# A change to a kernel

A Trainium2 kernel in raw Bass. Each change is traced through the code before it is run; then its result is given, and at the end why.

## The inputs

From the reference program:

~~~python
D_MODEL = 1024
BATCH = 1
SEQ = 256
DEPTH = 2
CTX_LEN = 256
GRID_W = 64
N_HEADS = 8
HEAD_DIM = 64
ATT_W = N_HEADS * HEAD_DIM
WIN_ROWS = 8
WIN_COLS = 16
HY_W = 512
HY_ORDER = 2
HY_SHORT = 3
HY_EMB = 33
HY_BANDS = (HY_EMB - 1) // 2
HY_FILT = 64
HY_DECAY_TARGET = 1e-2
HY_FAST_PCT = 0.3
HY_SLOW_PCT = 1.5
HY_MAX_DECAY = math.log(HY_DECAY_TARGET) / HY_FAST_PCT
HY_MIN_DECAY = math.log(HY_DECAY_TARGET) / HY_SLOW_PCT
HY_DECAY_SHIFT = 0.05
PROJ_W = 3 * ATT_W + 3 * HY_W + 2 * D_MODEL
D_FF = 2816
N_EXPERTS = 8
TOP_K = 2
N_DENSE = (DEPTH + 1) // 2
N_MOE = DEPTH // 2
N_MOD = 6
EPS = 1e-6
kernel_name = "hybrid_na_hyena_moe_dit_block"
_drawn_inputs = setup_inputs
def setup_inputs(seed: int = 0) -> dict:
    key = jax.random.key(seed)
    ks = jax.random.split(key, 32)
    f32 = jnp.float32
    def nrm(k, shape, s):
        return s * jax.random.normal(k, shape, f32)
    D = D_MODEL
    return {
        'x': nrm(ks[0], (BATCH, SEQ, D), 1.0),
        'c': nrm(ks[1], (BATCH, D), 1.0),
        'ctx': nrm(ks[2], (BATCH, CTX_LEN, D), 1.0),
        'c_ctx': nrm(ks[3], (D,), 1.0),
        'w_mod': nrm(ks[4], (DEPTH, D, N_MOD * D), 0.5 * D ** -0.5),
        'b_mod': nrm(ks[5], (DEPTH, N_MOD * D), 0.02),
        'norm1_g': 1.0 + nrm(ks[6], (DEPTH, D), 0.02),
        'norm2_g': 1.0 + nrm(ks[7], (DEPTH, D), 0.02),
        'w_in': nrm(ks[8], (DEPTH, D, PROJ_W), D ** -0.5),
        'rpb': nrm(ks[9], (DEPTH, N_HEADS, 2 * WIN_ROWS - 1, 2 * WIN_COLS - 1), 0.1),
        'hy_conv_w': nrm(ks[10], (DEPTH, HY_SHORT, 3 * HY_W), HY_SHORT ** -0.5),
        'hy_conv_b': nrm(ks[11], (DEPTH, 3 * HY_W), 0.02),
        'hy_w1': nrm(ks[12], (DEPTH, HY_EMB, HY_FILT), HY_EMB ** -0.5),
        'hy_b1': nrm(ks[13], (DEPTH, HY_FILT), 0.1),
        'hy_w2': nrm(ks[14], (DEPTH, HY_FILT, HY_FILT), HY_FILT ** -0.5),
        'hy_b2': nrm(ks[15], (DEPTH, HY_FILT), 0.1),
        'hy_w3': nrm(ks[16], (DEPTH, HY_FILT, HY_ORDER * HY_W), 0.05 * HY_FILT ** -0.5),
        'hy_freq': 1.0 + nrm(ks[17], (DEPTH, 2, HY_FILT), 0.02),
        'hy_bias': nrm(ks[18], (DEPTH, HY_ORDER, HY_W), 0.5),
        'w_pa': nrm(ks[19], (DEPTH, ATT_W, D), ATT_W ** -0.5),
        'w_pb': nrm(ks[20], (DEPTH, HY_W, D), HY_W ** -0.5),
        'w_o': nrm(ks[21], (DEPTH, D, D), D ** -0.5),
        'ffn_w1': nrm(ks[22], (N_DENSE, D, D_FF), D ** -0.5),
        'ffn_w3': nrm(ks[23], (N_DENSE, D, D_FF), D ** -0.5),
        'ffn_w2': nrm(ks[24], (N_DENSE, D_FF, D), D_FF ** -0.5),
        'moe_router': nrm(ks[25], (N_MOE, D, N_EXPERTS), D ** -0.5),
        'moe_w1': nrm(ks[26], (N_MOE, N_EXPERTS, D, D_FF), D ** -0.5),
        'moe_w3': nrm(ks[27], (N_MOE, N_EXPERTS, D, D_FF), D ** -0.5),
        'moe_w2': nrm(ks[28], (N_MOE, N_EXPERTS, D_FF, D), D_FF ** -0.5),
        'final_g': 1.0 + nrm(ks[29], (D,), 0.02),
    }
def setup_inputs(seed=0):
    import zlib
    import numpy as np
    out = dict(_drawn_inputs(seed))
    spreads = {}
    factors = {'norm1_g': 6.966,
     'norm2_g': 15.917,
     'rpb': 48.185,
     'hy_conv_b': 8.0,
     'hy_b1': 3.435,
     'hy_b2': 2.899,
     'hy_freq': 8.0,
     'final_g': 8.87}
    for name, (base, spread) in spreads.items():
        noise = np.random.default_rng([zlib.crc32(name.encode()), seed]).standard_normal(out[name].shape)
        drawn = base * np.exp(spread * noise) if base else spread * noise
        out[name] = __import__('jax').numpy.asarray(drawn.astype(out[name].dtype))
    for name, factor in factors.items():
        out[name] = (out[name] * factor).astype(out[name].dtype)
    return out
~~~

## The kernel

This version passes the check below. Parts that the changes do not touch are left out, as marked.

~~~python
import math
from contextlib import ExitStack
import numpy as np
import concourse.bass as bass
from concourse import mybir
F32 = mybir.dt.float32
R32 = mybir.dt.float32r
U32 = mybir.dt.uint32
ALU = mybir.AluOpType
ACT = mybir.ActivationFunctionType
AX = mybir.AxisListType.X
P = 128
D = 1024
DK = D // P
L = 256
TOK = 2 * L
PROJ = 5120
ATT_W, HY_W = 512, 512
OFF_U, OFF_GA, OFF_GB = 1536, 3072, 4096
HEADS, HD = 8, 64
GRID, WIN = 64, 16
# ... lines 22 to 25 left out
BLK = 256
NB = FF // BLK
NFFT = 384
BINS = 96
EPS = 1e-6
SCALE = HD ** -0.5
NEG = -1e30
# ... lines 33 to 42 stand in the diff
NU = len(ORDER)
POS = {u: j for j, u in enumerate(ORDER)}
def slot_before(j, slots):
    return j - slots if j >= slots else max(q for q in range(NU) if q % slots == j % slots) - NU
# ... lines 47 to 53 stand in the diff
            base[l][name] = n
            n += count
    return base, n
def build(nc, t, out):
    base, n_units = unit_bases()
    top = ExitStack()
    with top:
        def sem(name):
            return top.enter_context(nc.semaphore(name))
        def sb(stack, name, shape, dt=F32):
            return stack.enter_context(nc.sbuf_tensor(name, shape, dt))
        X = sb(top, "x_residual", [P, DK, TOK])
        ident = sb(top, "ident", [P, P])
        flip = sb(top, "flip", [P, P])
        ones = sb(top, "ones", [P, P])
# ... lines 69 to 85 stand in the diff
        sq = sb(top, "squares", [P, 2, TOK])
        router = sb(top, "router", [P, DK, NE])
        RTH = sb(top, "router_hi", [P, DK, NE], R32)
        RTL = sb(top, "router_lo", [P, DK, NE], R32)
        PS = top.enter_context(nc.psum_tensor("psum", [P, 8, 512], F32))
        st = ExitStack()
# ... lines 92 to 104 stand in the diff
        hy = ExitStack()
        spec = sb(hy, "filter_spectra", [BINS, 2, 5, HY_W])
# ... lines 107 to 112 stand in the diff
        fw1 = sb(fl, "filter_w1", [33, 64])
        fw2 = sb(fl, "filter_w2", [64, 64])
        fb = sb(fl, "filter_vectors", [64, 4])
# ... lines 116 to 121 stand in the diff
        Y = sb(cv, "product_spectrum", [BINS, 4, HY_W])
        pt = sb(cv, "product_terms", [BINS, 2, HY_W])
        zt = sb(cv, "conv_sum", [P, 4, L])
        cv.close()
# ... lines 126 to 131 left out
        bias = sb(at, "att_bias", [P, HEADS, 6 * GRID])
# ... lines 133 to 154 left out
        EH = sb(mo, "expert_hi", [P, SPLIT, 2048], R32)
# ... lines 156 to 166 left out
        GL = sb(mo, "gathered_lo", [P, DK, P], R32)
# ... lines 168 to 172 left out
        TL = sb(mo, "midT_lo", [P, 2, P], R32)
# ... lines 174 to 185 left out
        tri = sb(mo, "before", [P, P])
        iot = sb(mo, "iota", [P, L])
        mo.close()
        consts_in = sem("consts_in")
        x_in = sem("x_in")
        filt_in = sem("filt_in")
        bias_in = sem("bias_in")
        raw_in = [sem("raw_in0"), sem("raw_in1")]
        hi_done = sem("hi_done")
        lo_done = sem("lo_done")
# ... lines 196 to 207 stand in the diff
        y_t, y_vt, y_d, y_y, y_i, y_z = (sem("y_" + s) for s in ("t", "vt", "d", "y", "i", "z"))
        y_hi, y_lo = sem("y_hi"), sem("y_lo")
        a_s, a_sc, a_ex, a_t, a_pt, a_o = (sem("a_" + s) for s in ("s", "sc", "ex", "t", "pt", "o"))
        a_on, a_ot, a_hi, a_lo = (sem("a_" + s) for s in ("on", "ot", "hi", "lo"))
        a_flip, a_bias = sem("a_flip"), sem("a_bias")
        m_sig, m_sum, m_hi, m_lo = (sem("m_" + s) for s in ("sig", "sum", "hi", "lo"))
        up_silu, up_mid, up_hi, up_lo = (sem("up_" + s) for s in ("silu", "mid", "hi", "lo"))
# ... lines 215 to 226 left out
        evb, n = [{}, {}], 0
# ... lines 228 to 234 left out
        items_before = [0, 16, 32, 48, 56]
        block = top.enter_context(nc.Block())
        @block.sync
        def _(sp):
            def load(u, s, dst, src):
                sp.dma_start(dst, src).then_inc(raw_in[s], 16)
            def free(u):
                if not isinstance(u, int) or u >= 2:
                    sp.wait_ge(lo_done, u - 1)
            def std(w, col):
# ... lines 245 to 260 stand in the diff
                with sp.Fori(0, QKV_U // 2) as i:
                    for s in range(2):
                        free(b["qkv"] + 2 * i + s)
                        load(0, s, raw_std(s), std(t["w_in"][l], (2 * i + s) * BLK))
# ... lines 265 to 275 left out
                if l == 0:
                    with sp.Fori(0, NB) as i:
                        for s, w in enumerate(("ffn_w1", "ffn_w3")):
                            free(b["up"] + 2 * i + s)
# ... lines 280 to 285 stand in the diff
                                 .rearrange("(k p) c -> p k c", p=P))
            sp.wait_ge(lo_done, n_units)
            sp.wait_ge(unit_done, n_units)
            def experts(g):
                with sp.Fori(0, NE) as e:
                    E0 = g * NE + e
                    for j, (kind, b) in enumerate(ORDER):
                        sp.wait_ge(e_lo, NU + NU * E0 + slot_before(j, RAW) + 1)
                        dst = eraw[:, j % RAW, :]
                        if kind < 2:
                            w = t["moe_w1"] if kind == 0 else t["moe_w3"]
                            src = w[bass.ds(e * D, D), b * BLK:(b + 1) * BLK].rearrange("(k p) c -> p k c", p=P)
                            dst = dst.rearrange("p (k c) -> p k c", k=DK)
                        else:
                            src = t["moe_w2"][bass.ds(e * FF + b * BLK, BLK), :].rearrange("(k p) c -> p k c", p=P)
                            dst = dst.rearrange("p (k c) -> p k c", k=2)
                        sp.dma_start(dst, src).then_inc(e_in[j % RAW], 16)
            experts(0)
            sp.wait_ge(flag_ready, 1)
            with sp.If(sp.value_load(overi[0:1, 0:1], min_val=0, max_val=1) == 1):
                experts(1)
            sp.wait_ge(o_ready, DK)
            sp.dma_start(out.rearrange("(k p) t -> p k t", p=P), X[:, :, L:TOK]).then_inc(out_done, 16)
            sp.wait_ge(out_done, 16)
        @block.gpsimd
        def _(pool):
            def load(dst, src, s):
                pool.dma_start(dst, src).then_inc(s, 16)
            small = [(cvec[:], t["cc"]), (ident[:], t["ident"]), (flip[:], t["flip"]), (bmod[:], t["b_mod"]),
                     (g1[:], t["norm1_g"]), (g2[:], t["norm2_g"]), (gf[:], t["final_g"]),
                     (cw[:], t["hy_conv_w"]), (cb[:], t["hy_conv_b"]), (hyb[:], t["hy_bias"]),
                     (router[:], t["moe_router"])]
# ... lines 318 to 335 stand in the diff
                rp = t["rpb"]
                for h in range(HEADS):
# ... lines 338 to 341 left out
            pool.wait_ge(unit_done, n_units)
# ... lines 343 to 345 left out
        def _(act):
            A = nc.scalar.activation
            def hi(u, s, half):
                act.wait_ge(raw_in[s], 16 * half + 16)
                if not isinstance(u, int) or u >= 2:
                    act.wait_ge(unit_done, u - 1)
                A(WH[:, s, :], raw[:, s, :], ACT.Copy).then_inc(hi_done, 1)
# ... lines 353 to 356 left out
            def ahead_loop(b, i, stride, n):
                u0 = b + n + 2
                hi(u0 + stride * i, n % 2, u0 // 2 + (stride // 2) * i)
            def norm_roots(q):
                c0 = norm_c0[q]
                if q == 0:
                    act.wait_ge(x_in, 32)
                elif q < 4:
                    act.wait_ge(evac, (None, evb[0]["wo"] + WO_U, evb[0]["down"] + DK, evb[1]["wo"] + WO_U)[q])
                for k in range(DK):
                    if 8 * q + k >= 2:
                        act.wait_ge(n_pe, 8 * q + k - 1)
                    if q and k < 2:
                        act.wait_ge(n_lo, items_before[q])
                    A(sq[:, k % 2, c0:TOK], X[:, k, c0:TOK], ACT.Square).then_inc(n_sq, 1)
# ... lines 372 to 377 stand in the diff
                    for s in streams:
# ... lines 379 to 424 stand in the diff
                        ahead_loop(b["u"], i, 2, n)
                        act.wait_ge(unit_done, b["u"] + 2 * i + n + 1)
                        for j in range(2):
# ... lines 428 to 433 stand in the diff
                        act.wait_ge(y_t, n + 1)
                        if n:
# ... lines 436 to 439 left out
                        if o == 1:
                            act.wait_ge(y_z, n + 1)
                            A(OHH[:, :, s * L:(s + 1) * L], zt[:, :, :], ACT.Copy).then_inc(y_hi, 1)
# ... lines 443 to 446 left out
                def probs_out(n, width):
# ... lines 448 to 450 left out
                    A(PT[:, n % 2, 0:width], PS[:, 2 + n % 2, 0:width], ACT.Copy).then_inc(a_pt, 1)
# ... lines 452 to 466 left out
                mb = 4 * l
                if l == 0:
                    act.nop().then_inc(m_sig, 1)
                with act.Fori(0, 2) as i:
                    for n in range(6):
# ... lines 472 to 474 left out
                        if kind < 2:
                            act.wait_ge(m_lo, mb + 2 * i + pair + 1)
                            dst = sga if kind == 0 else sgb
# ... lines 478 to 564 left out
        def _(dve):
            V_ = nc.vector
            TT, TS, STT = V_.tensor_tensor, V_.tensor_scalar, V_.scalar_tensor_tensor
            chain = Chain(dve, dve_chain)
            link = chain.link
# ... lines 570 to 576 stand in the diff
                link(V_.reciprocal(rs[:, c0:TOK], rs[:, c0:TOK]))
                todo = [(k, s) for k in range(DK) for s in streams]
                first = items_before[q]
                def low(j):
                    k, s = todo[j]
# ... lines 582 to 588 stand in the diff
                    if j >= 2:
                        dve.wait_ge(n_lo, it - 1)
                    STT(sq[:, it % 2, 0:L], X[:, k, s * L:(s + 1) * L], scale[:, k, s:s + 1],
# ... lines 592 to 609 stand in the diff
            for l in range(2):
# ... lines 611 to 653 stand in the diff
                    for n in range(2):
                        lo(b["u"] + 2 * i + n + 2, n)
                        for j in range(2):
# ... lines 657 to 659 left out
                            row = U[:, bass.ds(m, 1), :].rearrange("p m (s t) -> p (m s) t", s=2)
# ... lines 661 to 665 left out
                        last.then_inc(evac, 1)
                    chain.exit()
                dve.wait_ge(evac, evb[l]["qkv"])
                for o in range(2):
                    for s in range(l, 2):
# ... lines 671 to 688 left out
                        cols = slice(s * L, (s + 1) * L)
# ... lines 690 to 693 left out
                        dst = zt[:, :, :] if o else U[:, 0:4, cols]
# ... lines 695 to 746 left out
                with dve.Fori(0, 2) as i:
                    chain.enter(i, 2, 2)
                    for n in range(6):
                        pair, kind = n // 3, n % 3
                        lo(b["merge"] + 6 * i + n + 2, n % 2)
                        if kind == 2:
                            q = 4 * l + 2 * i + pair
                            dve.wait_ge(unit_done, b["merge"] + 6 * i + n + 1)
# ... lines 755 to 757 left out
                            TT(sga[:, :, c0:TOK], sga[:, :, c0:TOK], sgb[:, :, c0:TOK], ALU.add).then_inc(m_sum, 1)
                            dve.wait_ge(m_hi, q + 1)
                            mm = bass.ds(2 * (2 * i + pair), 2)
                            TT(ML[:, mm, c0:TOK], sga[:, :, c0:TOK], MH[:, mm, c0:TOK].bitcast(F32), ALU.subtract).then_inc(m_lo, 1)
                    chain.exit()
                for n in range(WO_U):
                    if l == 0 or n < 2:
                        lo(b["wo"] + n + 2, n % 2)
                    dve.wait_ge(unit_done, b["wo"] + n + 1)
                    for j in range(2):
# ... lines 768 to 774 stand in the diff
                    norm_lo(1, SHIFT2, na2, HH, HL)
                    for s_ in (up_mid, up_lo):
                        dve.nop().then_inc(s_, 1)
                    with dve.Fori(0, NB) as i:
# ... lines 779 to 781 left out
                        dve.wait_ge(unit_done, b["up"] + 2 * i + 2)
                        TT(sq[:, :, :], sq[:, :, :], PS[:, 2:4, :], ALU.mult).then_inc(up_mid, 1)
                        dve.wait_ge(up_hi, i + 1)
                        TT(MDL[:, bass.ds(2 * i, 2), :], sq[:, :, :], MDH[:, bass.ds(2 * i, 2), :].bitcast(F32),
                           ALU.subtract).then_inc(up_lo, 1)
                    with dve.Fori(0, DK // 2) as i:
                        for mm in range(2):
                            for s in range(2):
                                lo(b["down"] + 4 * i + 2 * mm + s + 2, s)
                            dve.wait_ge(unit_done, b["down"] + 4 * i + 2 * mm + 2)
                            for s in range(2):
                                cols = slice(s * L, (s + 1) * L)
                                xm = X[:, bass.ds(2 * i + mm, 1), cols].rearrange("p m t -> p (m t)")
# ... lines 795 to 800 stand in the diff
                dve.wait_ge(r_pe, c + 1)
                link(V_.tensor_copy(logits[:, c, :], PS[:, c, 0:NE]))
                link(V_.max(tv[:, c, :], logits[:, c, :]))
                link(V_.max_index(ti[:, c, :], tv[:, c, :], logits[:, c, :]))
                V_.tensor_copy(tif[:, c, :], ti[:, c, :])
                TT(gt[:, c, 0:1], tv[:, c, 1:2], tv[:, c, 0:1], ALU.subtract).then_inc(r_mask, 1)
            dve.wait_ge(bias_in, 16 * 36)
            for c in range(2):
# ... lines 809 to 816 left out
                TT(msk[:, c, :], oh[:, c, 0, :], oh[:, c, 1, :], ALU.add).then_inc(r_mask, 1)
# ... lines 818 to 829 left out
            def experts(g):
# ... lines 831 to 852 left out
                def expert(e, last):
                    E0 = g * NE + e
                    for j, (kind, b) in enumerate(ORDER):
                        if kind == 0 and b:
                            turned(E0, b - 1)
                        if kind == 1:
                            dve.wait_ge(e_silu, NB * E0 + b + 1)
                            dve.wait_ge(e_use, NU + NU * E0 + j + 1)
                            TT(mid[:], sil[:], PS[:, 1, 0:BLK], ALU.mult).then_inc(e_mid, 1)
# ... lines 862 to 870 left out
                    V_.tensor_copy(yexp[:, 512:D], PS[:, 4, :]).then_inc(y_ev, 1)
                    if not last:
                        gathered(E0 + 1)
                    for r in range(4):
# ... lines 875 to 881 stand in the diff
                        for j in range(SPLIT - 2, SPLIT):
                            elo(E0 + 1, j)
# ... lines 884 to 892 left out
            dve.wait_ge(n_rt, 5)
            link(V_.reciprocal(rs[:, L:TOK], rs[:, L:TOK]))
            for k in range(DK):
                STT(X[:, k, L:TOK], X[:, k, L:TOK], gf[:, k:k + 1], rs[:, L:TOK], ALU.mult, ALU.mult).then_inc(o_ready, 1)
        @block.tensor
        def _(pe):
            MM, TR = nc.tensor.matmul, nc.tensor.transpose
# ... lines 900 to 903 left out
            def ready(u):
                pe.wait_ge(lo_done, u + 1)
            def cols(s, k, j):
                a = k * BLK + j * P
                return slice(a, a + P)
            def features(s, banks, c0, xh, xl, ks=range(DK), wk=None):
                for j in range(2):
                    for n, k in enumerate(ks):
                        w = n if wk is None else wk + n
                        last = mm3(PS[:, banks + j, c0:TOK], WH[:, s, cols(s, w, j)], WL[:, s, cols(s, w, j)],
                                   xh[:, k, c0:TOK], xl[:, k, c0:TOK], n == 0, n == len(ks) - 1)
                return last
            def norm_sums(q):
                c0 = norm_c0[q]
# ... lines 918 to 982 stand in the diff
                        if o:
                            pe.wait_ge(y_z, n - (2 - l) + 1)
# ... lines 985 to 1087 left out
                if l == 0:
                    pe.wait_ge(n_lo, items_before[1] + 16)
                    with pe.Fori(0, NB) as i:
                        ready(b["up"] + 2 * i)
                        pe.wait_ge(up_silu, i + 1)
                        features(0, 0, 0, HH, HL).then_inc(unit_done, 1)
                        ready(b["up"] + 2 * i + 1)
                        pe.wait_ge(up_mid, i + 1)
                        features(1, 2, 0, HH, HL).then_inc(unit_done, 1)
                    pe.wait_ge(up_lo, NB + 1)
                    with pe.Fori(0, DK // 2) as i:
                        for mm in range(2):
                            pe.wait_ge(evac, evb[l]["down"] + 2 * i + mm - 1)
                            for s in range(2):
                                ready(b["down"] + 4 * i + 2 * mm + s)
                                for n in range(11):
                                    w = slice(n * P, (n + 1) * P)
                                    k = 11 * s + n
# ... lines 1106 to 1111 stand in the diff
                x_ = slice(c * P, (c + 1) * P)
                for k in range(DK):
                    MM(PS[:, c, 0:NE], RH[:, k, x_], RTH[:, k, :], start=k == 0, stop=False)
# ... lines 1115 to 1122 left out
            MM(PS[:, 6, 0:NE], ones[:], msk[:, 1, :], start=False, stop=True).then_inc(r_rank, 1)
# ... lines 1124 to 1129 left out
            def experts(g):
# ... lines 1131 to 1142 left out
                def gather(e):
                    for q in range(2):
                        for k in range(4):
                            for c in range(2):
                                ins = MM(PS[:, 5 + q, k * P:(k + 1) * P], mo_ht[:, c, (4 * q + k) * P:(4 * q + k + 1) * P],
# ... lines 1148 to 1151 left out
                def up(E0, kind, b):
                    j = POS[(kind, b)]
                    pe.wait_ge(e_lo, NU + NU * E0 + j + 1)
                    for k in range(DK):
# ... lines 1156 to 1159 left out
                        ins = MM(o, GL[:, k, :], EH[:, j % SPLIT, w], start=False, stop=k == DK - 1)
                    ins.then_inc(e_use, 1)
                def turn_mid(E0, b):
                    pe.wait_ge(e_mid, NB * E0 + b + 2)
                    for k in range(2):
                        ins = TR(PS[:, 2, k * P:(k + 1) * P], mid[:, k * P:(k + 1) * P], ident[:])
# ... lines 1166 to 1216 left out
class Chain:
    def __init__(self, eng, sem):
        self.eng, self.sem, self.n, self.i, self.per = eng, sem, 0, None, 0
    def enter(self, i, per, trips):
        self.i, self.per, self.trips, self.start = i, per, trips, self.n
    def exit(self):
        assert self.n - self.start == self.per, (self.n - self.start, self.per)
        self.i, self.n = None, self.start + self.per * self.trips
    def link(self, ins):
        ins.then_inc(self.sem, 1)
        self.n += 1
        self.eng.wait_ge(self.sem, self.n if self.i is None else self.n + self.per * self.i)
# ... lines 1229 to 1235 left out
    decay = np.exp(-dist[:, None] * rates[None, :]) + 0.05
# ... lines 1237 to 1301 left out
~~~

## The check

Each version is built for the chip and then run in the instruction-level simulator with its race detector on. The run must end, and the outputs must be finite and agree with the reference within bounds. A version can fail by a data race, a semaphore race, a deadlock, NaN or inf, wrong values, a read of memory that it has not written, or a refusal by the build. The simulator fills memory that was never written with NaN and refuses most reads of bytes that still belong to an earlier tile.

## Change 1, to the kernel above

~~~diff
--- before.py
+++ after.py
@@ -33,10 +33,13 @@
 MAGIC = 1.5 * 2.0 ** 23
 TWO_PI_PARTS = (6.28125, 0.0019350051879882812, 3.0199157663446036e-07)
 PI_CLIP = 3.1415925
-TAPB = (0, 1, 5, 6)
+TAPB = (0, 4)
 SCB = (7, 0, 1, 2)
 N_SMALL, N_FILT = 11, 9
 MOD_U, U_U, QKV_U, MERGE_U, WO_U, UP_U, DOWN_U = 24, 6, 6, 12, 4, 22, 16
+MRING = 3
+MCH = 48
+MODB = 4
 SHIFT1, SCALE1, GATE1, SHIFT2, SCALE2, GATE2 = range(6)
 RAW, SPLIT = 6, 4
 ORDER = [(0, 0), (1, 0)] + [u for b in range(1, NB) for u in ((0, b), (1, b), (2, b - 1))] + [(2, NB - 1)]
@@ -47,7 +50,7 @@
 def unit_bases():
     base, n = [{}, {}], 0
     for l in range(2):
-        stages = [("mod", MOD_U), ("u", U_U), ("qkv", QKV_U), ("merge", MERGE_U), ("wo", WO_U)]
+        stages = [("u", U_U), ("qkv", QKV_U), ("merge", MERGE_U), ("wo", WO_U)]
         if l == 0:
             stages += [("up", UP_U), ("down", DOWN_U)]
         for name, count in stages:
@@ -69,17 +72,14 @@
         eps = sb(top, "eps", [P, 1])
         cvec = sb(top, "cvec", [P, DK, 2])
         svec = sb(top, "svec", [P, DK, 2])
-        SH = sb(top, "silu_c_hi", [P, DK, P], R32)
-        SL = sb(top, "silu_c_lo", [P, DK, P], R32)
-        mrow = sb(top, "modulation_rows", [2, 2, BLK])
-        bmod = sb(top, "b_mod", [P, 2, 48])
+        bmod = sb(top, "b_mod", [P, 2 * MCH])
         g1 = sb(top, "norm1_g", [P, 2, DK])
         g2 = sb(top, "norm2_g", [P, 2, DK])
         gf = sb(top, "final_g", [P, DK])
         cw = sb(top, "conv_w", [P, 2, 3, 12])
         cb = sb(top, "conv_b", [P, 2, 12])
         hyb = sb(top, "hyena_bias", [P, 2, 2, 4])
-        mod = sb(top, "modulation", [P, 48, 2])
+        mod = sb(top, "modulation", [P, 2 * MCH, 2])
         na1 = sb(top, "norm1_scale", [P, DK, 2])
         na2 = sb(top, "norm2_scale", [P, DK, 2])
         rs = sb(top, "rms", [P, TOK])
@@ -92,13 +92,15 @@
         raw = sb(st, "raw_units", [P, 2, 2048])
         WH = sb(st, "units_hi", [P, 2, 2048], R32)
         WL = sb(st, "units_lo", [P, 2, 2048], R32)
+        m1 = ExitStack()
+        mraw1 = sb(m1, "mod1_units", [P, MRING, 2048])
+        m1.close()
         HH = sb(st, "h_hi", [P, DK, TOK], R32)
         HL = sb(st, "h_lo", [P, DK, TOK], R32)
         mix = ExitStack()
         fi = ExitStack()
         decay = sb(fi, "decay", [P, 2, 2, HY_W])
         fw3 = sb(fi, "filter_w3", [64, 2, HY_W])
-        taps = sb(fi, "filter_taps", [P, 2, HY_W])
         fi.close()
         OHH = sb(mix, "hyena_out_hi", [P, 4, TOK], R32)
         OHL = sb(mix, "hyena_out_lo", [P, 4, TOK], R32)
@@ -107,6 +109,9 @@
         dftf = sb(hy, "dft_forward", [P, 2, 4 * BINS])
         dftk = sb(hy, "dft_filter", [P, 2, 5 * BINS])
         dfti = sb(hy, "dft_inverse", [BINS, 4, L])
+        m0 = ExitStack()
+        mraw0 = sb(m0, "mod0_units", [P, MRING, 2048])
+        m0.close()
         U = sb(hy, "hyena_u", [P, 12, TOK])
         fl = ExitStack()
         posT = sb(fl, "positions", [33, L])
@@ -116,6 +121,7 @@
         arg = sb(fl, "sine_argument", [64, 2, L])
         turns = sb(fl, "sine_turns", [64, L])
         act1 = sb(fl, "filter_act", [64, 2, L])
+        taps = sb(fl, "filter_taps", [P, 2, 2, HY_W])
         fl.close()
         cv = ExitStack()
         VT = sb(cv, "tokens_major", [P, 2, HY_W])
@@ -196,12 +202,12 @@
         unit_done = sem("unit_done")
         evac = sem("evac")
         dve_chain = sem("dve_chain")
-        act_chain = sem("act_chain")
+        pool_chain = sem("pool_chain")
         s_ready = sem("s_ready")
-        sl_ready = sem("sl_ready")
-        md_row, md_tr, md_out = (sem("md_" + n_) for n_ in ("row", "turn", "out"))
+        m_in = [sem(f"m_in{n_}") for n_ in range(MRING)]
+        md_pe, md_out = sem("md_pe"), sem("md_out")
         setup_done = sem("setup_done")
-        f_pe, f_dv, f_ac = sem("f_pe"), sem("f_dv"), sem("f_ac")
+        f_pe, f_po, f_ac, f_dv = (sem("f_" + s) for s in ("pe", "po", "ac", "dv"))
         n_sq, n_pe, n_rt = sem("n_sq"), sem("n_pe"), sem("n_rt")
         n_t, n_hi, n_lo = sem("n_t"), sem("n_hi"), sem("n_lo")
         c_ac = sem("c_ac")
@@ -245,16 +251,21 @@
                 return w[:, bass.ds(col, BLK)].rearrange("(k p) c -> p k c", p=P)
             def raw_std(s):
                 return raw[:, s, :].rearrange("p (k c) -> p k c", k=DK)
+            def mod_load(l, u, n):
+                dst = (mraw0, mraw1)[l][:, n, :].rearrange("p (k c) -> p k c", k=DK)
+                sp.dma_start(dst, std(t["w_mod"][l], u * BLK)).then_inc(m_in[n], 16)
             for l in range(2):
                 b = base[l]
-                for s in range(2):
-                    free(b["mod"] + s)
-                    load(0, s, raw_std(s), std(t["w_mod"][l], BLK * s))
-                with sp.Fori(1, MOD_U // 2) as i:
+                if l == 0:
+                    for n in range(MRING):
+                        mod_load(0, n, n)
                     for s in range(2):
-                        free(b["mod"] + 2 * i + s)
-                        load(0, s, raw_std(s), std(t["w_mod"][l], (2 * i + s) * BLK))
-                with sp.Fori(0, U_U // 2) as i:
+                        load(0, s, raw_std(s), std(t["w_in"][l], OFF_U + s * BLK))
+                    with sp.Fori(1, MOD_U // MRING) as i:
+                        for n in range(MRING):
+                            sp.wait_ge(md_pe, MRING * i + n - MRING + 1)
+                            mod_load(0, MRING * i + n, n)
+                with sp.Fori(1 - l, U_U // 2) as i:
                     for s in range(2):
                         free(b["u"] + 2 * i + s)
                         load(0, s, raw_std(s), std(t["w_in"][l], OFF_U + (2 * i + s) * BLK))
@@ -280,6 +291,11 @@
                             load(0, s, raw_std(s), std(t[w], i * BLK))
                     with sp.Fori(0, DK) as i:
                         for s in range(2):
+                            if s == 1:
+                                sp.wait_ge(unit_done, b["down"])
+                                for n in range(MRING):
+                                    sp.wait_ge(md_pe, MOD_U + MRING * i + n - MRING + 1)
+                                    mod_load(1, MRING * i + n, n)
                             free(b["down"] + 2 * i + s)
                             load(0, s, raw[:, s, 0:11 * P].rearrange("p (k c) -> p k c", k=11),
                                  t["ffn_w2"][s * 11 * P:(s + 1) * 11 * P, bass.ds(i * P, P)]
@@ -318,18 +334,35 @@
             assert len(small) == N_SMALL
             for dst, src in small:
                 load(dst, src, consts_in)
-            load(X[:, :, 0:L], t["ctxT"].rearrange("(k p) t -> p k t", p=P), x_in)
-            load(X[:, :, L:TOK], t["xT"].rearrange("(k p) t -> p k t", p=P), x_in)
+            chain = Chain(pool, pool_chain)
+            link = chain.link
+            TS, STT = nc.gpsimd.tensor_scalar, nc.gpsimd.scalar_tensor_tensor
+            def sine_argument(l, j):
+                pool.wait_ge(f_ac, 14 * l + 2 * j + 1)
+                a = arg[:, j, :]
+                link(TS(a, a, fb[:, 2 * j + 1:2 * j + 2], None, ALU.mult))
+                link(TS(turns[:], a, 1.0 / (2 * math.pi), MAGIC, ALU.mult, ALU.add))
+                link(TS(turns[:], turns[:], MAGIC, None, ALU.subtract))
+                for c in TWO_PI_PARTS:
+                    link(STT(a, turns[:], -c, a, ALU.mult, ALU.add))
+                TS(a, a, PI_CLIP, -PI_CLIP, ALU.min, ALU.max).then_inc(f_po, 1)
             for l in range(2):
                 if l == 1:
-                    pool.wait_ge(unit_done, base[1]["mod"])
+                    pool.wait_ge(unit_done, base[1]["u"])
                     pool.wait_ge(evac, evb[0]["down"] + DK)
-                filt = [(dftf[:], t["dftf"]), (dftk[:], t["dftk"]), (dfti[:], t["dfti"]), (posT[:], t["posT"]),
-                        (decay[:], t["decay"]), (fw1[:], t["hy_w1"][l]), (fw2[:], t["hy_w2"][l]),
-                        (fw3[:], t["hy_w3"][l].rearrange("f (o c) -> f o c", o=2)), (fb[:], t["fvec"][l])]
+                filt = [(posT[:], t["posT"]), (fw1[:], t["hy_w1"][l]), (fw2[:], t["hy_w2"][l]), (fb[:], t["fvec"][l]),
+                        (fw3[:], t["hy_w3"][l].rearrange("f (o c) -> f o c", o=2)),
+                        (decay[:], t["decay"]), (dftk[:], t["dftk"]), (dftf[:], t["dftf"]), (dfti[:], t["dfti"])]
                 assert len(filt) == N_FILT
                 for dst, src in filt:
                     load(dst, src, filt_in)
+                if l == 0:
+                    load(X[:, :, 0:L], t["ctxT"].rearrange("(k p) t -> p k t", p=P), x_in)
+                    load(X[:, :, L:TOK], t["xT"].rearrange("(k p) t -> p k t", p=P), x_in)
+                    pool.wait_ge(consts_in, 16 * N_SMALL)
+                pool.wait_ge(filt_in, 16 * N_FILT * (l + 1))
+                for j in range(2):
+                    sine_argument(l, j)
                 pool.wait_ge(y_z, (4 if l == 0 else 6))
                 pool.wait_ge(y_lo, (2 if l == 0 else 3))
                 load(mask[:], t["mask"], bias_in)
@@ -372,6 +405,7 @@
                 act.wait_ge(n_pe, 8 * q + 8)
                 A(rs[:, c0:TOK], PS[:, 7, c0:TOK], ACT.Sqrt, bias=eps[:, 0:1], scale=1.0 / D).then_inc(n_rt, 1)
             def norm_hi(q, shift, hh):
+                mb = MCH * (q // 2) + shift * DK
                 streams = range(1 if q == 3 else 0, 2)
                 it = items_before[q]
                 for k in range(DK):
@@ -379,46 +413,36 @@
                         act.wait_ge(n_t, it + 1)
                         dst = hh[:, k, 0:L] if q == 3 else hh[:, k, s * L:(s + 1) * L]
                         A(dst, sq[:, it % 2, 0:L], ACT.Identity,
-                          bias=mod[:, shift * DK + k, s:s + 1]).then_inc(n_hi, 1)
+                          bias=mod[:, mb + k, s:s + 1]).then_inc(n_hi, 1)
                         if q == 3:
                             A(mo_h[:, k, :], sq[:, it % 2, 0:L], ACT.Identity,
-                              bias=mod[:, shift * DK + k, s:s + 1]).then_inc(n_hi, 1)
+                              bias=mod[:, mb + k, s:s + 1]).then_inc(n_hi, 1)
                         it += 1
             act.wait_ge(consts_in, 16 * N_SMALL)
-            act.wait_ge(setup_done, 4)
-            A(svec[:], cvec[:], ACT.Silu).then_inc(act_chain, 1)
-            act.wait_ge(act_chain, 1)
-            A(SH[:, :, 0:2], svec[:], ACT.Copy).then_inc(s_ready, 1)
+            act.wait_ge(setup_done, 2)
+            A(svec[:], cvec[:], ACT.Silu).then_inc(s_ready, 1)
             A(RTH[:], router[:], ACT.Copy).then_inc(r_split, 1)
-            cb_seen = 0
+            for s in range(2):
+                hi(s, s, 0)
+            def spectra_out(l):
+                for q in range(10):
+                    act.wait_ge(f_pe, 13 * l + 4 + q)
+                    A(spec[:, q // 5, q % 5, :], PS[0:BINS, q % 8, :], ACT.Copy).then_inc(f_ac, 1)
             conv_items = 0
             att_n = att_q = 0
             for l in range(2):
                 b = base[l]
                 c0 = 0 if l == 0 else L
+                if l == 1:
+                    norm_roots(2)
                 for j in range(2):
-                    act.wait_ge(f_dv, 4 * l + j + 1)
+                    act.wait_ge(f_pe, 13 * l + j + 1)
+                    A(arg[:, j, :], PS[0:64, 6, 0:L], ACT.Identity, bias=fb[:, 2 * j:2 * j + 1]).then_inc(f_ac, 1)
+                    act.wait_ge(f_po, 2 * l + j + 1)
                     A(act1[:, j, :], arg[:, j, :], ACT.Sin).then_inc(f_ac, 1)
-                for o in range(2):
-                    act.wait_ge(f_pe, 5 * l + 4 + o)
-                    for g in range(5):
-                        last = A(spec[:, o, g, :], PS[0:BINS, g, :], ACT.Copy)
-                    last.then_inc(f_ac, 1)
-                def mod_row(i, n):
-                    act.wait_ge(unit_done, b["mod"] + 2 * i + n + 1)
-                    act.wait_ge(md_tr, MOD_U * l + 2 * i + n + 1)
-                    A(mrow[:, n, :], PS[0:2, n, 0:BLK], ACT.Copy).then_inc(md_row, 1)
-                if l == 0:
-                    hi(0, 0, 0)
-                    hi(1, 1, 0)
-                    for n in range(2):
-                        hi(2 + n, n, 1)
-                        mod_row(0, n)
-                with act.Fori(1 - l, MOD_U // 2) as i:
-                    for n in range(2):
-                        ahead_loop(b["mod"], i, 2, n)
-                        mod_row(i, n)
-                norm_roots(2 * l)
+                if l == 0:
+                    norm_roots(0)
+                    spectra_out(0)
                 norm_hi(2 * l, SHIFT1, HH)
                 with act.Fori(0, U_U // 2) as i:
                     for n in range(2):
@@ -428,6 +452,8 @@
                             m = 4 * i + 2 * n + j
                             A(U[:, m, c0:TOK], PS[:, 2 * n + j, c0:TOK], ACT.Identity,
                               bias=cb[:, l, bass.ds(m, 1)], scale=cw[:, l, 1, bass.ds(m, 1)]).then_inc(c_ac, 1)
+                if l == 1:
+                    spectra_out(1)
                 for o in range(2):
                     for s in range(1 if l else 0, 2):
                         n = conv_items
@@ -570,7 +596,15 @@
             def lo(u, s):
                 dve.wait_ge(hi_done, u + 1)
                 TT(WL[:, s, :], raw[:, s, :], WH[:, s, :].bitcast(F32), ALU.subtract).then_inc(lo_done, 1)
-            def norm_lo(q, shift, scale, hh, hl):
+            def mod_out(l, i):
+                for n in range(MRING):
+                    u = MOD_U * l + MRING * i + n
+                    dve.wait_ge(md_pe, u + 1)
+                    m = bass.ds(2 * u, 2)
+                    TT(mod[:, m, :], PS[:, MODB, 4 * n:4 * n + 4].rearrange("p (m s) -> p m s", s=2),
+                       bmod[:, m].unsqueeze(2).to_broadcast([P, 2, 2]), ALU.add).then_inc(md_out, 1)
+            def norm_lo(q, shift, scale, hh, hl, between=None):
+                mb = MCH * (q // 2) + shift * DK
                 c0 = norm_c0[q]
                 streams = range(1 if q == 3 else 0, 2)
                 dve.wait_ge(n_rt, q + 1)
@@ -582,7 +616,7 @@
                     it = first + j
                     dve.wait_ge(n_hi, it + 1 if q < 3 else first + 2 * (j + 1))
                     dst = slice(0, L) if q == 3 else slice(s * L, (s + 1) * L)
-                    STT(hl[:, k, dst], sq[:, it % 2, 0:L], mod[:, shift * DK + k, s:s + 1],
+                    STT(hl[:, k, dst], sq[:, it % 2, 0:L], mod[:, mb + k, s:s + 1],
                         hh[:, k, dst].bitcast(F32), ALU.add, ALU.subtract).then_inc(n_lo, 1)
                 for j, (k, s) in enumerate(todo):
                     it = first + j
@@ -592,18 +626,18 @@
                         rs[:, s * L:(s + 1) * L], ALU.mult, ALU.mult).then_inc(n_t, 1)
                     if j:
                         low(j - 1)
+                    if between:
+                        between(j)
                 low(len(todo) - 1)
             V_.memset(ones[:], 1.0).then_inc(setup_done, 1)
             V_.memset(eps[:], EPS).then_inc(setup_done, 1)
-            V_.memset(SH[:].bitcast(F32), 0.0).then_inc(setup_done, 1)
-            V_.memset(SL[:].bitcast(F32), 0.0).then_inc(setup_done, 1)
-            dve.sem_inc(md_out, 2)
             dve.sem_inc(evac, 2)
-            dve.wait_ge(setup_done, 4)
-            dve.wait_ge(s_ready, 1)
-            TT(SL[:, :, 0:2], svec[:], SH[:, :, 0:2].bitcast(F32), ALU.subtract).then_inc(sl_ready, 1)
+            dve.wait_ge(setup_done, 2)
             dve.wait_ge(r_split, 1)
             TT(RTL[:], router[:], RTH[:].bitcast(F32), ALU.subtract).then_inc(r_split, 1)
+            for s in range(2):
+                lo(s, s)
+            dve.wait_ge(consts_in, 16 * N_SMALL)
             dve.wait_ge(x_in, 32)
             conv_items = conv_c = 0
             att_n = att_q = 0
@@ -611,43 +645,28 @@
                 b = base[l]
                 c0 = 0 if l == 0 else L
                 ns = 2 - l
-                dve.wait_ge(filt_in, 16 * N_FILT * (l + 1))
-                for j in range(2):
-                    dve.wait_ge(f_pe, 5 * l + j + 1)
-                    a = arg[:, j, :]
-                    link(TS(a, PS[0:64, 7, 0:L], fb[:, 2 * j:2 * j + 1], fb[:, 2 * j + 1:2 * j + 2], ALU.add, ALU.mult))
-                    link(TS(turns[:], a, 1.0 / (2 * math.pi), MAGIC, ALU.mult, ALU.add))
-                    link(TS(turns[:], turns[:], MAGIC, None, ALU.subtract))
-                    for c in TWO_PI_PARTS:
-                        link(STT(a, turns[:], -c, a, ALU.mult, ALU.add))
-                    TS(a, a, PI_CLIP, -PI_CLIP, ALU.min, ALU.max).then_inc(f_dv, 1)
-                dve.wait_ge(f_pe, 5 * l + 3)
-                for o in range(2):
-                    if o:
-                        dve.wait_ge(f_pe, 5 * l + 4)
-                    for pc in range(2):
-                        last = TT(taps[:, pc, :], PS[:, TAPB[2 * o + pc], :], decay[:, pc, o, :], ALU.mult)
-                    last.then_inc(f_dv, 1)
-                def mod_out(i, n):
-                    dve.wait_ge(md_tr, MOD_U * l + 2 * i + n + 3)
-                    m = bass.ds(4 * i + 2 * n, 2)
-                    TT(mod[:, m, :], PS[:, 2 + n, 0:4].rearrange("p (m s) -> p m s", s=2),
-                       bmod[:, l, m].unsqueeze(2).to_broadcast([P, 2, 2]), ALU.add).then_inc(md_out, 1)
-                if l == 0:
-                    dve.wait_ge(consts_in, 16 * N_SMALL)
-                    for n in range(4):
-                        lo(n, n % 2)
-                        if n >= 2:
-                            mod_out(0, n - 2)
-                with dve.Fori(1 - l, MOD_U // 2) as i:
-                    for n in range(2):
-                        lo(b["mod"] + 2 * i + n + 2, n)
-                        mod_out(i, n)
-                dve.wait_ge(md_out, 2 + MOD_U * (l + 1))
-                for s in range(2):
-                    link(STT(na1[:, :, s], mod[:, SCALE1 * DK:(SCALE1 + 1) * DK, s], 1.0, g1[:, l, :], ALU.add, ALU.mult))
-                    link(STT(na2[:, :, s], mod[:, SCALE2 * DK:(SCALE2 + 1) * DK, s], 1.0, g2[:, l, :], ALU.add, ALU.mult))
-                norm_lo(2 * l, SHIFT1, na1, HH, HL)
+                def decayed(l):
+                    dve.wait_ge(f_pe, 13 * l + 3)
+                    for o in range(2):
+                        for pc in range(2):
+                            TT(taps[:, o, pc, :], PS[:, TAPB[l] + 2 * o + pc, :], decay[:, pc, o, :],
+                               ALU.mult).then_inc(f_dv, 1)
+                def norm_scale(scale, which, g):
+                    for s in range(2):
+                        link(STT(scale[:, :, s], mod[:, MCH * l + which * DK:MCH * l + (which + 1) * DK, s], 1.0,
+                                 g[:, l, :], ALU.add, ALU.mult))
+                if l == 0:
+                    for i in range(3):
+                        mod_out(0, i)
+                    decayed(0)
+                    dve.wait_ge(md_out, 3 * MRING)
+                norm_scale(na1, SCALE1, g1)
+                norm_lo(2 * l, SHIFT1, na1, HH, HL, lambda j: mod_out(0, 3 + j // 3) if l == 0 and j % 3 == 2 else None)
+                if l == 0:
+                    dve.wait_ge(md_out, MOD_U)
+                if l == 1:
+                    decayed(1)
+                norm_scale(na2, SCALE2, g2)
                 Ust = U[:, :, :].rearrange("p m (s t) -> p m s t", s=2)
                 with dve.Fori(0, U_U // 2) as i:
                     chain.enter(i, 4, U_U // 2)
@@ -768,7 +787,7 @@
                         for s in range(l, 2):
                             m = 2 * n + j
                             cols = slice(s * L, (s + 1) * L)
-                            last = STT(X[:, m, cols], PS[:, 2 * (n % 2) + j, cols], mod[:, GATE1 * DK + m, s:s + 1],
+                            last = STT(X[:, m, cols], PS[:, 2 * (n % 2) + j, cols], mod[:, MCH * l + GATE1 * DK + m, s:s + 1],
                                        X[:, m, cols], ALU.mult, ALU.add)
                     last.then_inc(evac, 1)
                 if l == 0:
@@ -795,6 +814,8 @@
                                 last = STT(xm, PS[:, mm, cols], mod[:, bass.ds(GATE2 * DK + 2 * i + mm, 1), s],
                                            xm, ALU.mult, ALU.add)
                             last.then_inc(evac, 1)
+                            mod_out(1, 2 * i + mm)
+                    dve.wait_ge(md_out, 2 * MOD_U)
                 else:
                     norm_lo(3, SHIFT2, na2, RH, RL)
             for c in range(2):
@@ -875,7 +896,7 @@
                         dve.wait_ge(sc_pe, 4 * E0 + r + 5)
                         for j in range(2):
                             f = 2 * r + j
-                            ins = STT(X[:, f, L:TOK], PS[:, SCB[r], j * L:(j + 1) * L], mod[:, GATE2 * DK + f, 1:2],
+                            ins = STT(X[:, f, L:TOK], PS[:, SCB[r], j * L:(j + 1) * L], mod[:, MCH + GATE2 * DK + f, 1:2],
                                       X[:, f, L:TOK], ALU.mult, ALU.add)
                         ins.then_inc(sc_ev, 1)
                     if not last:
@@ -918,65 +939,73 @@
                 for k in range(DK):
                     pe.wait_ge(n_sq, 8 * q + k + 1)
                     MM(PS[:, 7, c0:TOK], ones[:], sq[:, k % 2, c0:TOK], start=k == 0, stop=k == DK - 1).then_inc(n_pe, 1)
-            pe.wait_ge(setup_done, 4)
+            def mod_units(l, i):
+                for n in range(MRING):
+                    pe.wait_ge(m_in[n], 16 * (MOD_U // MRING * l + i + 1))
+                    if l or not isinstance(i, int) or i:
+                        pe.wait_ge(md_out, MOD_U * l + MRING * i + n - MRING + 1)
+                    for j in range(2):
+                        for k in range(DK):
+                            last = MM(PS[:, MODB, 4 * n + 2 * j:4 * n + 2 * j + 2], (mraw0, mraw1)[l][:, n, cols(0, k, j)],
+                                      svec[:, k, :], start=k == 0, stop=k == DK - 1)
+                    last.then_inc(md_pe, 1)
+            def hyena_inputs(l):
+                with pe.Fori(0, U_U // 2) as i:
+                    for n in range(2):
+                        ready(base[l]["u"] + 2 * i + n)
+                        pe.wait_ge(evac, evb[l]["u"] + 2 * i + n - 1)
+                        features(n, 2 * n, L * l, HH, HL).then_inc(unit_done, 1)
+                pe.wait_ge(evac, evb[l]["qkv"])
+            pe.wait_ge(setup_done, 2)
+            pe.wait_ge(s_ready, 1)
             conv_items = 0
             att_n = att_q = 0
             for l in range(2):
                 b = base[l]
                 c0 = 0 if l == 0 else L
+                if l == 1:
+                    norm_sums(2)
                 pe.wait_ge(filt_in, 16 * N_FILT * (l + 1))
-                MM(PS[0:64, 7, 0:L], fw1[:], posT[:], start=True, stop=True).then_inc(f_pe, 1)
-                pe.wait_ge(f_ac, 4 * l + 1)
-                MM(PS[0:64, 7, 0:L], fw2[:], act1[:, 0, :], start=True, stop=True).then_inc(f_pe, 1)
-                pe.wait_ge(f_ac, 4 * l + 2)
+                MM(PS[0:64, 6, 0:L], fw1[:], posT[:], start=True, stop=True).then_inc(f_pe, 1)
+                if l == 0:
+                    mod_units(0, 0)
+                pe.wait_ge(f_ac, 14 * l + 2)
+                MM(PS[0:64, 6, 0:L], fw2[:], act1[:, 0, :], start=True, stop=True).then_inc(f_pe, 1)
+                if l == 0:
+                    mod_units(0, 1)
+                pe.wait_ge(f_ac, 14 * l + 4)
+                if l == 1:
+                    pe.wait_ge(n_rt, 3)
                 for o in range(2):
                     for pc in range(2):
-                        last = MM(PS[:, TAPB[2 * o + pc], :], act1[:, 1, pc * P:(pc + 1) * P], fw3[:, o, :], start=True, stop=True)
+                        last = MM(PS[:, TAPB[l] + 2 * o + pc, :], act1[:, 1, pc * P:(pc + 1) * P], fw3[:, o, :],
+                                  start=True, stop=True)
                 last.then_inc(f_pe, 1)
-                for o in range(2):
-                    pe.wait_ge(f_dv, 4 * l + 3 + o)
-                    if o:
-                        pe.wait_ge(f_ac, 4 * l + 3)
-                    for g in range(5):
-                        for c in range(2):
-                            last = MM(PS[0:BINS, g, :], dftk[:, c, g * BINS:(g + 1) * BINS], taps[:, c, :], start=c == 0, stop=c == 1)
+                if l == 0:
+                    mod_units(0, 2)
+                    norm_sums(0)
+                    pe.wait_ge(n_rt, 1)
+                    pe.wait_ge(md_out, 3 * MRING)
+                else:
+                    pe.wait_ge(n_lo, items_before[2] + 16)
+                    hyena_inputs(1)
+                pe.wait_ge(f_dv, 4 * l + 4)
+                for q in range(10):
+                    if q >= 8:
+                        pe.wait_ge(f_ac, 14 * l + 4 + q - 7)
+                    o, g = q // 5, q % 5
+                    for c in range(2):
+                        last = MM(PS[0:BINS, q % 8, :], dftk[:, c, g * BINS:(g + 1) * BINS], taps[:, o, c, :],
+                                  start=c == 0, stop=c == 1)
                     last.then_inc(f_pe, 1)
-                pe.wait_ge(sl_ready, 1)
-                pe.wait_ge(f_ac, 4 * l + 4)
-                def mod_unit(u, n):
-                    ready(b["mod"] + u)
-                    for k in range(DK):
-                        w = slice(k * BLK, (k + 1) * BLK)
-                        MM(PS[:, n, 0:BLK], SH[:, k, :], WH[:, n, w], start=k == 0, stop=False)
-                        MM(PS[:, n, 0:BLK], SL[:, k, :], WH[:, n, w], start=False, stop=False)
-                        last = MM(PS[:, n, 0:BLK], SH[:, k, :], WL[:, n, w], start=False, stop=k == DK - 1)
-                    last.then_inc(unit_done, 1)
-                def mod_turn(u, n):
-                    pe.wait_ge(md_row, MOD_U * l + u + 1)
-                    pe.wait_ge(md_out, MOD_U * l + u + 1)
-                    for j in range(2):
-                        last = MM(PS[:, 2 + n, 2 * j:2 * j + 2], mrow[:, n, j * P:(j + 1) * P], ident[0:2, 0:2],
-                                  start=True, stop=True)
-                    last.then_inc(md_tr, 1)
-                if l == 0:
-                    pe.sem_inc(md_tr, 2)
-                mod_unit(0, 0)
-                with pe.Fori(0, MOD_U // 2 - 1) as i:
-                    mod_unit(2 * i + 1, 1)
-                    mod_turn(2 * i, 0)
-                    mod_unit(2 * i + 2, 0)
-                    mod_turn(2 * i + 1, 1)
-                mod_unit(MOD_U - 1, 1)
-                for n in range(2):
-                    mod_turn(MOD_U - 2 + n, n)
-                norm_sums(2 * l)
-                pe.wait_ge(n_lo, items_before[2 * l] + 16)
-                with pe.Fori(0, U_U // 2) as i:
-                    for n in range(2):
-                        ready(b["u"] + 2 * i + n)
-                        pe.wait_ge(evac, evb[l]["u"] + 2 * i + n - 1)
-                        features(n, 2 * n, c0, HH, HL).then_inc(unit_done, 1)
-                pe.wait_ge(evac, evb[l]["qkv"])
+                if l == 0:
+                    pe.wait_ge(f_ac, 9)
+                    with pe.Fori(3, MOD_U // MRING) as i:
+                        mod_units(0, i)
+                    pe.wait_ge(n_lo, 16)
+                pe.wait_ge(f_ac, 14 * l + 14)
+                if l == 0:
+                    hyena_inputs(0)
                 for o in range(2):
                     for s in range(l, 2):
                         n = conv_items
@@ -1106,6 +1135,7 @@
                                     last = mm3(PS[:, mm, :], WH[:, s, w], WL[:, s, w], MDH[:, k, :], MDL[:, k, :],
                                                k == 0, k == FK - 1)
                                 last.then_inc(unit_done, 1)
+                            mod_units(1, 2 * i + mm)
             pe.wait_ge(n_lo, 56)
             pe.wait_ge(r_split, 2)
             for c in range(2):
~~~

### Trace

1. The hunks in order.
- Constants: `TAPB = (0, 4)`, `MRING = 3`, `MCH = 48`, `MODB = 4`. Stage "mod" leaves `unit_bases`.
- Buffers: `SH`, `SL` and `mrow` go. `bmod` and `mod` hold both layers. `mraw1` overlays `HH`/`HL`, `mraw0` overlays `U`, and `taps` moves into `fl`.
- Semaphores: `pool_chain`, `m_in[3]`, `md_pe`, `f_po`.
- SP: modulation loads go through the ring, layer 1's inside the down loop.
- Pool: filter loads are reordered, and `sine_argument` runs on GpSimd.
- ACT: layer offset in `mod`, Identity out of bank 6, `spectra_out` over ten banks modulo 8.
- DVE: `mod_out` reads bank 4; `decayed`, `norm_scale` and `between` are added.
- PE: `mod_units` writes bank 4, taps use banks 0-3 or 4-7, and spectra and `hyena_inputs` are reordered.

2. Overlay of `mraw0` and `mraw1`. `mraw0` takes 3*2048*4 = 24576 bytes per partition, and `U` takes 12*512*4 = 24576, so the ring ends where `U` does. ACT writes `U` after `hyena_inputs`, which PE issues after all eight `mod_units(0, i)`. `mraw1` takes 24576 of the 32768 bytes of `HH`+`HL`. Its loads wait `unit_done >= b["down"]`, so every up unit has read `HH`/`HL`. Layer 1's norm writes follow the DVE's wait `md_out >= 48`. Both overlays close.

3. Ring of loads. SP for unit u waits `md_pe >= u-2`, so unit u-3 has left the slot. At u = 3 that is 1, at u = 12 it is 10, at u = 23 it is 21. PE waits `m_in[n]` at 16*(8l+i+1): 16 first, 128 at i = 7, 144 for layer 1's first, 256 last. Each slot gets eight loads a layer, each issued after the previous one was consumed. No increments mix.

4. Does the down loop lock up? At i = 1, s = 1, SP waits `md_pe >= 25+n`, i.e. units 24 to 26. PE issues those after the down units of i = 0, both of which SP has loaded. At i = 7 the last value waited is 45, met by the previous trip. It advances.

5. Filter counts. Per layer ACT adds 2+2+10 = 14 to `f_ac`, PE adds 3+10 = 13 to `f_pe`, the DVE adds 4 to `f_dv`, and Pool adds 2 to `f_po`. Pool's j = 0 waits `14*l + 1`, the Identity copy; `Sin` waits `2*l + 1`. PE's second layer waits `14*l + 2`, after bank 6 was read. GpSimd touches only SBUF here, since ACT does the PSUM read, which respects the Trainium skill's PSUM page. Each dependent Pool operation has a chain wait.

6. Banks of the spectra at layer 0. q = 0..3 overwrite tap banks after `f_dv >= 4`. q = 4 takes bank 4 after `md_out >= 9`, q = 6 takes bank 6 after `f_ac >= 4`, and q = 7 takes bank 7 after `n_rt >= 1`. q = 8 waits `f_ac >= 5` and q = 9 waits 6. Modulation returns to bank 4 after `f_ac >= 9`, which covers the copy of q = 4. `hyena_inputs` follows 14. These close.

7. Modulation order at layer 0. Nine units fill `mod` rows 0-17, which contain SHIFT1 (0-7) and SCALE1 (8-15). `between` runs at j = 2, 5, 8, 11, 14 and gives i = 3..7, so unit 23 is written before `md_out >= 24`. `norm_hi` reads after `n_t`, which follows the earlier wait. The DVE needs no later PE modulation before `decayed(0)`, so PE, ACT and DVE move forward.

8. Can PE write bank 4 while the DVE reads it? PE writes `PS[:, MODB, 4 * n + 2 * j:...]`; the DVE reads `PS[:, MODB, 4 * n:4 * n + 4]`. All three slots lie in bank 4, on all 128 partitions.
- u = 0: `md_pe` becomes 1 and the DVE may read columns 0-3. PE's u = 1 waits only `m_in[1] >= 16`, since the `md_out` wait is skipped for l = 0, i = 0, and then writes columns 4-7.
- u = 4: PE waits `md_out >= 2`, so the reads of units 2 and 3 may be outstanding.
- u = 23: PE waits `md_out >= 21`, leaving units 21 and 22 outstanding.
- Layer 1, u = 24: the wait is 22, already met; u = 25 then runs beside the read of unit 24.
The bytes differ and the bank does not. The Trainium skill's PSUM page states that two engines in one bank and quadrant collide even at disjoint columns, and asks for guarding by bank × quadrant. In these cases no increment on either side orders PE's writes after those reads. This is a conflict in the printed lines.

9. Could accumulation bits also be spoiled? Each `start` clears the bank's bits, but every two-column group finishes before the next begins, and a cleared bit keeps data. Values survive; the conflict of step 8 stays.

10. Does bank 4 also see a same-byte overlap at the layer boundary? In the last down trip the DVE does `last.then_inc(evac, 1)` and only then `mod_out(1, 7)`, reading columns 0-11 for units 45-47. PE's unit 47 waits `md_out >= 45`, which leaves those three reads unconfirmed. At layer 1 PE goes through `norm_sums(2)` (`n_sq` from ACT, which waits that `evac`), `filt_in` (Pool waits the same `evac`), `f_ac` and `n_rt >= 3`, all from ACT and Pool. Then `MM(PS[:, TAPB[l] + 2 * o + pc, :]` with `TAPB[1] = 4` writes all 512 columns of bank 4. No term of that chain follows `mod_out(1, 7)`. The DVE will normally be long finished, but nothing orders the two.

11. Bank 7 at layer 1 closes with `n_rt >= 3`. `decayed(1)` reads banks 4-7 while `hyena_inputs(1)` writes 0-3, which are disjoint, and spectra wait `f_dv >= 8`. `decay` at layer 1 reuses old `OHH` bytes after all down evacuations, which closes as well. The host shape of `b_mod` is left out.

12. Weighing. Arithmetic, counts, overlays and progress hold. The first thing met is bank 4 shared by PE writes and DVE reads from the first modulation units, with no guard by bank. The unordered tap write at layer 1 is a second, later fault of the same class. The forecast is an access conflict reported by the race detector; the remaining doubt is whether disjoint columns of one bank are reported and how the later pair is ordered by the detector.

Verdict before the run: it fails with a data race (chance of passing: 22 in 100).

### Result

The version was refused by the build.

~~~text
ValueError: I-1041: Engine Pool is invalid for TensorScalarPtr instruction. Must be DVE. A scalar_tensor_tensor runs only on the Vector engine (DVE), and the compiler refuses the program. Use nc.vector.scalar_tensor_tensor
  line 1329, in kernel: build(nc, t, out)
  line 326, in build: @block.gpsimd
  line 365, in _: sine_argument(l, j)
  line 347, in sine_argument: link(STT(a, turns[:], -c, a, ALU.mult, ALU.add))
~~~

## Why change 1 failed

Another version passed the same check. Against the failing version (the hunks that bear on the fault; 6 others are left out):

~~~diff
--- before.py
+++ after.py
@@ -120,6 +120,7 @@
         fb = sb(fl, "filter_vectors", [64, 4])
         arg = sb(fl, "sine_argument", [64, 2, L])
         turns = sb(fl, "sine_turns", [64, L])
+        part = sb(fl, "sine_part", [64, L])
         act1 = sb(fl, "filter_act", [64, 2, L])
         taps = sb(fl, "filter_taps", [P, 2, 2, HY_W])
         fl.close()
@@ -336,7 +337,7 @@
                 load(dst, src, consts_in)
             chain = Chain(pool, pool_chain)
             link = chain.link
-            TS, STT = nc.gpsimd.tensor_scalar, nc.gpsimd.scalar_tensor_tensor
+            TS = nc.gpsimd.tensor_scalar
             def sine_argument(l, j):
                 pool.wait_ge(f_ac, 14 * l + 2 * j + 1)
                 a = arg[:, j, :]
@@ -344,7 +345,8 @@
                 link(TS(turns[:], a, 1.0 / (2 * math.pi), MAGIC, ALU.mult, ALU.add))
                 link(TS(turns[:], turns[:], MAGIC, None, ALU.subtract))
                 for c in TWO_PI_PARTS:
-                    link(STT(a, turns[:], -c, a, ALU.mult, ALU.add))
+                    link(TS(part[:], turns[:], -c, None, ALU.mult))
+                    link(nc.gpsimd.tensor_tensor(a, a, part[:], ALU.add))
                 TS(a, a, PI_CLIP, -PI_CLIP, ALU.min, ALU.max).then_inc(f_po, 1)
             for l in range(2):
                 if l == 1:
~~~

The change moves the sine argument reduction from the DVE to Pool and binds `TS, STT = nc.gpsimd.tensor_scalar, nc.gpsimd.scalar_tensor_tensor`. The first three Pool operations are `TS` calls, which the build accepted. The loop `for c in TWO_PI_PARTS:` then reaches `link(STT(a, turns[:], -c, a, ALU.mult, ALU.add))`, and the build stops there: a scalar_tensor_tensor runs only on the Vector engine. That rule comes from the message. The same call stood in the passing kernel, but under the DVE's `STT = V_.scalar_tensor_tensor`, and the engine protected it.

The repair drops `STT` from the Pool names, adds `part`, and splits each step into `TS(part[:], turns[:], -c, None, ALU.mult)` and a linked `tensor_tensor(a, a, part[:], ALU.add)`. Each half has its own chain wait, so the dependent reads stay ordered. This cures the refusal, because no such instruction remains on Pool. The message names only the `STT` call, so the six hunks left out of this diff are not needed to explain it.

On a chip. The build refuses this version, so no program exists and nothing reaches a chip.

The trace in hindsight. Step 5 is where the fault was missed, though its statements hold. It says of `sine_argument` that "GpSimd touches only SBUF here" and that each dependent operation has a chain wait. It tested memory and ordering and assumed that every instruction form moved from the DVE exists on Pool. The printed `nc.gpsimd.scalar_tensor_tensor`, an operation that the old code issued only through `V_`, was the place to ask. A refusal by the build comes before any race, so the ranking in step 12 fell with it.

Steps 8 and 10 named two further faults, neither shown by this result (not run). The hunks printed here do not touch bank 4 or those waits, so they do not settle either point. The counts of step 8 hold: at u = 23 the wait `md_out >= 21` covers units 0 to 20 and leaves units 21 and 22 open, and at u = 4 the wait value 2 leaves units 2 and 3 open.

To carry over. When a change moves vector work to GpSimd, check each instruction form against what that engine accepts, here `scalar_tensor_tensor`, before checking its memory and its waits.
